# A change to a kernel

A Trainium2 kernel in raw Bass. Each change is traced through the code before it is run; then its result is given, and at the end why.

## The inputs

From the reference program:

~~~python
D_MODEL = 1024
BATCH = 1
SEQ = 512
DEPTH = 2
CTX_LEN = 256
GRID_W = 64
D_MIX = D_MODEL
ML_HEADS = 4
ML_DV = D_MIX // (2 * ML_HEADS)
ML_DK = ML_DV // 2
ML_CHUNK = 64
CONV_W = 5
NA_HEADS = 8
NA_DH = (D_MIX - ML_HEADS * ML_DV) // NA_HEADS
NA_WIN_H = 8
NA_WIN_W = 16
NA_QB = 16
NA_BAND_W = 2 * NA_WIN_W
ROPE_BASE = 10000.0
PEER_HEADS = 8
PEER_NKEYS = 128
PEER_EXPERTS = PEER_NKEYS * PEER_NKEYS
PEER_TOPK = 16
PEER_DKEY = 256
PEER_TB = 128
N_MOD = 6
ML_QK_W = 2 * ML_HEADS * ML_DK
ML_V_W = ML_HEADS * ML_DV
ML_G_W = 4 * ML_HEADS
NA_W = NA_HEADS * NA_DH
D_IN = ML_QK_W + 2 * ML_V_W + ML_G_W + 3 * NA_W
DEEPNORM_ALPHA = (2.0 * DEPTH) ** 0.25
DEEPNORM_BETA = (8.0 * DEPTH) ** -0.25
LN_EPS = 1e-5
kernel_name = 'hybrid_mlstm_natten_peer_dit'
_drawn_inputs = setup_inputs
def setup_inputs(seed: int = 0) -> dict:
    key = jax.random.key(seed)
    ks = jax.random.split(key, 20)
    f32 = jnp.float32
    def nrm(k, shape, scale):
        return scale * jax.random.normal(k, shape, f32)
    L = DEPTH
    gate_base = jnp.repeat(jnp.array([0.0, 3.0, 0.0, 3.0], f32), ML_HEADS)
    return {
        'x': nrm(ks[0], (BATCH, SEQ, D_MODEL), 1.0),
        'c': nrm(ks[1], (BATCH, D_MODEL), 1.0),
        'ctx': nrm(ks[2], (BATCH, CTX_LEN, D_MODEL), 1.0),
        'c_ctx': nrm(ks[3], (D_MODEL,), 1.0),
        'ada_w': nrm(ks[4], (L, D_MODEL, N_MOD * D_MODEL), D_MODEL ** -0.5),
        'ada_b': nrm(ks[5], (L, N_MOD * D_MODEL), 0.02),
        'w_in': nrm(ks[6], (L, D_MODEL, D_IN), D_MODEL ** -0.5),
        'b_gate': gate_base + nrm(ks[7], (L, ML_G_W), 0.1),
        'conv_w': nrm(ks[8], (L, CONV_W, ML_QK_W), CONV_W ** -0.5),
        'ml_norm_w': 1.0 + nrm(ks[9], (L, ML_V_W), 0.1),
        'na_rpb': nrm(ks[10], (L, NA_HEADS, 2 * NA_WIN_H - 1, 2 * NA_WIN_W - 1), 0.1),
        'w_out': nrm(ks[11], (L, D_MIX, D_MODEL), DEEPNORM_BETA * D_MIX ** -0.5),
        'ln1_w': 1.0 + nrm(ks[12], (L, D_MODEL), 0.1),
        'ln1_b': nrm(ks[13], (L, D_MODEL), 0.02),
        'peer_wq': nrm(ks[14], (L, D_MODEL, PEER_HEADS * PEER_DKEY), D_MODEL ** -0.5),
        'peer_keys': nrm(ks[15], (L, PEER_HEADS, 2, PEER_NKEYS, PEER_DKEY // 2), (PEER_DKEY // 2) ** -0.5),
        'peer_up': nrm(ks[16], (L, PEER_EXPERTS, D_MODEL), D_MODEL ** -0.5),
        'peer_down': nrm(ks[17], (L, PEER_EXPERTS, D_MODEL), DEEPNORM_BETA),
        'ln2_w': 1.0 + nrm(ks[18], (L, D_MODEL), 0.1),
        'ln2_b': nrm(ks[19], (L, D_MODEL), 0.02),
    }
def setup_inputs(seed=0):
    import zlib
    import numpy as np
    out = dict(_drawn_inputs(seed))
    spreads = {}
    factors = {'na_rpb': 4.967}
    for name, (base, spread) in spreads.items():
        noise = np.random.default_rng([zlib.crc32(name.encode()), seed]).standard_normal(out[name].shape)
        drawn = base * np.exp(spread * noise) if base else spread * noise
        out[name] = jnp.asarray(drawn.astype(out[name].dtype))
    for name, factor in factors.items():
        out[name] = (out[name] * factor).astype(out[name].dtype)
    return out
~~~

## The kernel

This version passes the check below. Parts that the changes do not touch are left out, as marked.

~~~python
from contextlib import ExitStack
import numpy as np
import concourse.bass as bass
from concourse import mybir
F32 = mybir.dt.float32
U32 = mybir.dt.uint32
BF16 = mybir.dt.bfloat16
ALU = mybir.AluOpType
ACT = mybir.ActivationFunctionType
AX = mybir.AxisListType
P = 128
D = 1024
KD = D // P
L = 2
CTX, SEQ = 256, 512
NT, NCT = (CTX + SEQ) // P, CTX // P
T = CTX + SEQ
GRID_W = 64
ROWS = SEQ // GRID_W
MLH, DV, DK = 4, 128, 64
NAH, DH = 8, 64
QB, BAND, WIN = 16, 32, 16
NBAND = GRID_W // QB
BAND_LO = [min(max(b * QB - WIN // 2, 0), GRID_W - BAND) for b in range(NBAND)]
LOC = ROWS * BAND
N_MOD = 6
SH1, SC1, G1, SH2, SC2, G2 = range(N_MOD)
D_IN = 3088
COL_ML, COL_V, COL_O, COL_G, COL_NQ, COL_NK, COL_NV = 0, 512, 1024, 1536, 1552, 2064, 2576
PH, NKEY, TOPK = 8, 128, 16
NEXP = NKEY * NKEY
ALPHA = (2.0 * L) ** 0.25
EPS = 1e-5
LOWEST = -3.0e38
MASKED = -1.0e30
# ... lines 36 to 41 stand in the diff
    p = np.arange(P)
    c[:, C_ID:C_ID + P] = np.eye(P)
    for m in range(P):
        if m % DK < DK // 2:
# ... lines 46 to 64 left out
    def __init__(self, eng, sem, token=None):
        self.eng, self.sem, self.token, self.n = eng, sem, token, 0
    def link(self, ins):
        self.n += 1
        ins.then_inc(self.sem, 1)
        self.eng.wait_ge(self.sem, self.n)
        return ins
# ... lines 72 to 75 left out
def proj_jobs(l):
    q_ctx = l < L - 1
    jobs = []
    for k in range(KD):
# ... lines 80 to 102 left out
OFF_F = [sum(6 - m for m in range(i)) * P for i in range(6)]
# ... lines 104 to 107 left out
def at_b(i, j):
    if i < NCT:
        return OFF_B[i] + ((j - NCT) * P if j >= NCT else 4 * P + j * P)
    return OFF_B[i] + (j - NCT) * P
def b_sources(j):
    return list(range(j, NCT)) if j < NCT else [0, 1] + list(range(j, NT))
def tile_spans(l):
    return [(0, 1), (1, 2), (2, NT - 1), (NT - 1, NT)] if l < L - 1 else [(0, NT - NCT - 1), (NT - NCT - 1, NT - NCT)]
def attention_jobs(l):
    return [(b, h) for b in range(NBAND + (NCT if l < L - 1 else 0)) for h in range(NAH)]
SCORE_SLOTS = 3
OUT_BANK = (3, 6)
# ... lines 120 to 137 left out
def build(nc, xin, cT, consts, ada_w, ada_b, w_in, wg, bg, convw, ml_norm_w, bias, w_out, ln1, wqT, keysT,
          updown, ln2, mod_d, negm_d, out):
    with ExitStack() as ctx:
        def sb(name, shape, dt=F32):
# ... lines 142 to 151 stand in the diff
        iota = CN[:, C_IOTA:C_IOTA + TOPK]
        class Region:
            def __init__(self, at=0):
                self.at = at
            def __call__(self, *shape):
                n = int(np.prod(shape))
                v = arena[:, self.at:self.at + n]
                self.at += n
                assert self.at <= ARENA_W, self.at
                if len(shape) == 2:
                    return v.rearrange("p (a b) -> p a b", a=shape[0])
                if len(shape) == 3:
# ... lines 164 to 172 stand in the diff
        nk = r(4, T)
        vband_at = r.at
        vband = r(2 * NBAND + NCT, 512)
        vml_at = r.at
# ... lines 177 to 181 left out
        r = Region(mixer_top)
        uT = r(KD, T)
        wch = r(3, KD, P)
        wtok_at = r.at
        wtok = r(2, KD, 512)
        wgs = r(KD, 16)
# ... lines 188 to 191 left out
        proj_top = r.at
        r = Region(sigo_at)
        raw = r(2, 776)
        ysil = r(2, 512)
        assert r.at <= sigo_at + NT * 512
        r = Region(vml_at)
        cvs = r(2, 776)
        rt = r(2, 512)
# ... lines 200 to 205 stand in the diff
        mixT = r(KD, T)
        mixT_end = r.at
        assert 2 * N_BLK <= mixT_end - mixer_top
        H = r(NT, 512)
# ... lines 210 to 217 left out
        WD2 = [r(2, N_BLK), Region(mixer_top)(2, N_BLK)]
# ... lines 219 to 223 left out
        prob = r(SCORE_SLOTS, 512)
        probT = r(2, 512)
        nmax = r(SCORE_SLOTS)
        rsum = r(SCORE_SLOTS)
# ... lines 228 to 234 stand in the diff
        wk_flat = wk.rearrange("p k n -> p (k n)")
        sc2r, sh2r = r(D), r(D)
        keys_at = r.at
        u = r(D)
        u_next = r(D)
        uTs = r(KD, P)
        g2r = r(D)
        ln2r = r(2, D)
        junk = r(D)
# ... lines 244 to 265 left out
        ring = r(RING, 2 * D)
        keys = Region(keys_at)(2 * PH, NKEY)
        assert keys_at + 2 * PH * NKEY <= mixer_top
        r = Region(mixT_end)
        ln1r = r(2, D)
        wq_slots = [r(D)]
        assert r.at <= heads_top
        r = Region(heads_top)
        wo = r(KD, D)
        assert r.at <= wd_at + 2 * N_BLK
        g1r = r(2, D)
        tmp = r(2, D)
        wq_slots += [r(D), r(D)]
# ... lines 279 to 281 left out
        ps = [ctx.enter_context(nc.psum_tensor(f"ps{i}", [P, 512], F32)) for i in range(8)]
        sems = {}
        def sem(name):
            if name not in sems:
                sems[name] = ctx.enter_context(nc.semaphore(name))
            return sems[name]
# ... lines 288 to 295 left out
        def reset(e, who, scope, ch=None):
            if who == "dve":
                for name, x in sems.items():
                    if name.startswith(scope):
                        ins = e.sem_clear(x)
                ch.link(ins)
# ... lines 302 to 323 stand in the diff
            for l in range(L):
                jobs = proj_jobs(l)
                e.dma_start(wgs[:], wg[l]).then_inc(sem("L.small_loaded"), 16)
                e.dma_start(bgs[0:8, :], bg[l]).then_inc(sem("L.small_loaded"), 16)
                e.dma_start(convs[:], convw[l]).then_inc(sem("L.small_loaded"), 16)
                e.dma_start(cosr, consts[:, C_COS:C_COS + SEQ]).then_inc(sem("L.rotary_loaded"), 16)
                e.dma_start(sinr, consts[:, C_SIN:C_SIN + SEQ]).then_inc(sem("L.rotary_loaded"), 16)
# ... lines 331 to 345 left out
                e.wait_ge(sem("L.proj_mm"), last_job(jobs, "X"))
# ... lines 347 to 349 left out
                last = {w: max(ordinals(jobs)[n] for n, j in enumerate(jobs) if j[0] == "B" and j[1] >= NCT and j[3] == w) for w in "va"}
                e.wait_ge(sem("L.proj_evac_v"), last["v"])
                e.wait_ge(sem("L.proj_evac_a"), last["a"])
                for b in range(NBAND):
                    for q in range(P // BAND):
                        at = (q % 2) * GRID_W + BAND_LO[b]
                        e.dma_start(vband[q * BAND:(q + 1) * BAND, 2 * b:2 * b + 2, :],
                                    vlat[at:at + BAND, q // 2:NT - NCT:2, :]).then_inc(sem("L.bands_placed"), 16)
                meet(e, "sp")
                e.dma_start(nwrow, ml_norm_w[l:l + 1, :].to_broadcast([P, 512])).then_inc(sem("L.nw_loaded"), 16)
                for h in range(MLH):
                    if h >= 2:
                        e.wait_ge(sem("L.decay_ready"), (h - 1) * NT)
                    for d in range(2):
                        e.dma_start(negm[:, h % 2, d, :], negm_d[l, d, h:h + 1, :].to_broadcast([P, T])).then_inc(sem(f"L.negm_loaded{h % 2}"), 16)
                e.dma_start(masks.rearrange("p a b -> p (a b)"), consts[:, C_MASK:C_MASK + NBAND * LOC]).then_inc(sem("L.masks_loaded"), 16)
                for n in range(2 * NBAND):
                    if n == 2:
                        e.wait_ge(sem("L.num_ready"), MLH * (NT - (0 if l < L - 1 else NCT)))
                        e.dma_start(wo[:], w_out[l].rearrange("(k p) n -> p k n", p=P)).then_inc(sem("L.wo_loaded"), 16)
                    if n >= 2:
                        e.wait_ge(sem("L.bias_used"), 4 * (n - 1))
# ... lines 372 to 377 stand in the diff
                e.dma_start(keys[:], keysT[l]).then_inc(sem("L.keys_loaded"), 16)
                for c in range(2 * PH):
                    if c >= len(wq_slots):
                        e.wait_ge(sem("L.wk_mm"), 2 * (c - len(wq_slots) + 1))
                    e.dma_start(wq_slots[c % len(wq_slots)], wqT[l, c * P:(c + 1) * P, :]).then_inc(sem(f"L.wq_loaded{c % len(wq_slots)}"), 16)
                    if c == 0:
                        e.dma_start(ln1r[:].rearrange("p a b -> p (a b)"), ln1[l:l + 1, :].to_broadcast([P, 2 * D])).then_inc(sem("L.row1_loaded"), 16)
                    if c == 2:
                        if l < L - 1:
                            mod_row(g1r[:, 1], 1, G1, "L.row1_loaded")
                        mod_row(sc2r, cnd, SC2, "L.u_rows_loaded")
                        mod_row(sh2r, cnd, SH2, "L.u_rows_loaded")
                meet(e, "sp")
                mod_row(g2r, cnd, G2, "L.row2_loaded")
                e.dma_start(ln2r[:].rearrange("p a b -> p (a b)"), ln2[l:l + 1, :].to_broadcast([P, 2 * D])).then_inc(sem("L.row2_loaded"), 16)
                if l < L - 1:
                    e.wait_ge(sem("L.u_ready"), NCT)
                    mod_row(sc2r, 1, SC2, "L.u_rows_changed")
                    mod_row(sh2r, 1, SH2, "L.u_rows_changed")
                    e.wait_ge(sem("L.acc_free"), NCT + 1)
                    mod_row(g2r, 1, G2, "L.g_row_changed")
# ... lines 399 to 401 left out
            for t in range(NT - NCT):
                e.wait_ge(sem("L.tile_done"), t + 1)
                e.dma_start(out[0, t * P:(t + 1) * P, :], X[:, NCT + t, :]).then_inc(sem("out_stored"), 16)
# ... lines 405 to 424 stand in the diff
                q_ctx = l < L - 1
                t0 = 0 if q_ctx else NCT
                jobs = proj_jobs(l)
                count = {"v": 0, "a": 0}
                freed = []
# ... lines 430 to 441 stand in the diff
                        tiles = range(NCT, NT) if part == "x" else range(NCT)
                        for a, t in enumerate(tiles):
                            mm = e.transpose(bank[:, a * P:(a + 1) * P], X[:, t, i * P:(i + 1) * P], ident)
                    elif kind == "G":
# ... lines 446 to 449 left out
                        for k in range(KD):
                            mm = e.matmul(bank[0:8, 0:width], wgs[:, k, 8 * i:8 * i + 8], uT[:, k, cols], start=(k == 0), stop=(k == KD - 1))
                    elif kind in "MQK":
                        c = i + {"M": 0, "Q": 4, "K": 8}[kind]
                        e.wait_ge(sem(f"L.wch_loaded{c % 3}"), 16 * (c // 3 + 1))
                        for k in range(KD):
                            mm = e.matmul(bank[:, 0:width], wch[:, c % 3, k, :], uT[:, k, cols], start=(k == 0), stop=(k == KD - 1))
                    elif kind == "R":
                        e.wait_ge(sem("L.silu_done"), i + 1)
                        mm = e.matmul(bank[:], rot, ysil[:, i % 2, :], start=True, stop=True)
                    elif kind == "X":
                        e.wait_ge(sem("L.gates_done"), 1)
                        for a, g in enumerate((gF, gB, eF, eB)):
                            for t in range(NT):
                                o = (a * NT + t) * 8
                                mm = e.transpose(bank[:, o:o + 8], g[:, t * P:(t + 1) * P], ident[0:8, 0:8])
                    elif kind in "VO":
# ... lines 467 to 469 left out
                        for k in range(KD):
                            mm = e.matmul(bank[:], uT[:, k, i * P:(i + 1) * P], wtok[:, s, k, :], start=(k == 0), stop=(k == KD - 1))
                    else:
                        if i == NCT:
                            e.wait_ge(sem("L.wtok_loaded0"), 32)
# ... lines 475 to 480 stand in the diff
                    if m >= 2:
                        e.wait_ge(sem("L.w_ready"), m - 1)
                    kk = mlqk[o:o + DK, 2 + h // 2, i * P:(i + 1) * P]
                    mm = e.matmul(ps[m % 2][:], kk, mlqk[o:o + DK, h // 2, CTX:T], start=True, stop=True)
                    if i < NCT and q_ctx:
                        mm = e.matmul(ps[2 + m % 2][:, 0:CTX], kk, mlqk[o:o + DK, h // 2, 0:CTX], start=True, stop=True)
                    mm.then_inc(sem("L.s_ready"), 1)
                def head_sums(h, j):
# ... lines 489 to 493 left out
                    bank = ps[4 + m % 2]
                    for d, src, at in ((0, list(range(j + 1)), at_f), (1, b_sources(j), at_b)):
                        for i in src:
                            mm = e.matmul(bank[:, d * (DV + 1):(d + 1) * (DV + 1)], WD2[h % 2][:, d, at(i, j):at(i, j) + P],
                                          vml[:, i, h, :], start=(i == src[0]), stop=(i == src[-1]))
                    mm.then_inc(sem("L.num_ready"), 1)
# ... lines 500 to 506 left out
                def scores(n):
# ... lines 508 to 510 left out
                    bank = ps[n % SCORE_SLOTS]
                    o, c = (h % 2) * DH, h // 2
                    q = nq[o:o + DH, c, CTX + b * P:CTX + (b + 1) * P] if b < NBAND else nq[o:o + DH, c, (b - NBAND) * P:(b - NBAND + 1) * P]
                    if b < NBAND:
                        kb = nk[o:o + DH, c, CTX:T].rearrange("p (r w) -> p r w", w=GRID_W)[:, :, BAND_LO[b]:BAND_LO[b] + BAND]
                        e.matmul(bank[:, 0:LOC], q, kb, start=True, stop=True)
                    e.matmul(bank[:, LOC:512], q, nk[o:o + DH, c, 0:CTX], start=True, stop=True).then_inc(sem("L.s_att"), 1)
                def turn(n):
# ... lines 519 to 524 left out
                    for a in range(0 if att[n][0] < NBAND else 2, 4):
                        mm = e.transpose(ps[4 + n % 2][:, a * P:(a + 1) * P], prob[:, n % SCORE_SLOTS, a * P:(a + 1) * P], ident)
                    mm.then_inc(sem("L.pT_mm"), 1)
                def values(n):
# ... lines 529 to 533 left out
                    for a in range(first, 4):
                        vt = 2 * b + a if a < 2 else 2 * NBAND + a - 2
                        mm = e.matmul(ps[OUT_BANK[n % 2]][:, 0:P], vband[:, vt, (h // 2) * P:(h // 2 + 1) * P],
                                      probT[:, n % 2, a * P:(a + 1) * P], start=(a == first), stop=(a == 3))
                    mm.then_inc(sem("L.o_mm"), 1)
                def turn_mlstm(k):
# ... lines 540 to 542 left out
                    for h in range(MLH):
                        mm = e.transpose(ps[7][:, h * P:(h + 1) * P], H[:, t0 + k, h * P:(h + 1) * P], ident)
                    mm.then_inc(sem("L.mlT"), 1)
# ... lines 546 to 557 left out
                for t in range(t0, NT):
# ... lines 559 to 561 left out
                    for hf in range(2):
                        for k in range(KD):
                            mm = e.matmul(ps[2 * (m % 2) + hf][:], mixT[:, k, t * P:(t + 1) * P], wo[:, k, hf * 512:(hf + 1) * 512],
                                          start=(k == 0), stop=(k == KD - 1))
                    mm.then_inc(sem("L.y_ready"), 1)
                    for c in key_chunks(m, NT - t0):
# ... lines 568 to 570 left out
                        for j in range(2):
# ... lines 572 to 574 left out
                            for k in range(4):
                                mm = e.matmul(ps[4 + n % 4][:, k * P:(k + 1) * P], wq_slots[c % len(wq_slots)][:, (4 * j + k) * P:(4 * j + k + 1) * P],
                                              keys[:, c, :], start=True, stop=True)
                            mm.then_inc(sem("L.wk_mm"), 1)
                meet(e, "pe")
                nt = NT - t0
                def turn_u(t):
                    e.wait_ge(sem("L.u_ready"), t + 1)
                    for k in range(KD):
                        mm = e.transpose(ps[4 + k // 4][:, (k % 4) * P:(k % 4 + 1) * P], u_next[:, k * P:(k + 1) * P], ident)
                    mm.then_inc(sem("L.uT_mm"), 1)
                def key_scores(unit, h, lead):
                    if lead < 2 or unit >= 1:
                        e.wait_ge(sem("L.route_read"), unit + 2 - lead)
                    bank = ps[2 + (unit % 2 if lead == 2 else 0)]
                    for k in range(KD):
                        mm = e.matmul(bank[:, 0:2 * NKEY], uTs[:, k, :], wk_flat[:, bass.ds(h * (2 * NKEY) + k * (2 * PH * NKEY), 2 * NKEY)],
                                      start=(k == 0), stop=(k == KD - 1))
                    mm.then_inc(sem("L.key_mm"), 1)
                def weigh(n, k):
                    e.wait_ge(sem("L.diag_ready"), n + (k + 1))
                    for hf in range(2):
                        mm = e.matmul(ps[hf][:], diag[:, k % 2, :], ring[:, k % RING, D + hf * 512:D + (hf + 1) * 512],
                                      start=False, stop=False, skip_group_check=True)
                    mm.then_inc(sem("L.slot_done"), 1)
                def tile(t, more):
                    e.wait_ge(sem("L.acc_free"), t + 1)
                    for hf in range(2):
                        e.matmul(ps[hf][:], zero, ln2r[:, 0, 0:512], start=True, stop=False, skip_group_check=True)
# ... lines 604 to 617 left out
                    for hf in range(2):
                        mm = e.matmul(ps[hf][:], zero, ln2r[:, 0, 0:512], start=False, stop=True, skip_group_check=True)
                    mm.then_inc(sem("L.acc_ready"), 1)
# ... lines 621 to 632 left out
                if l < L - 1:
                    meet(e, "pe")
                    reset(e, "pe", "L.")
        @block.scalar
# ... lines 637 to 643 stand in the diff
                t0 = 0 if q_ctx else NCT
                jobs = proj_jobs(l)
                n_conv = [0]
                def silu(c):
# ... lines 648 to 650 left out
                    if q_ctx or c >= 2:
                        e.activation(mlqk[:, c, 0:CTX], cvs[:, c % 2, 0:CTX], ACT.Silu).then_inc(sem("L.silu_ctx"), 1)
                    e.activation(ysil[:, c % 2, :], cvs[:, c % 2, 260:772], ACT.Silu).then_inc(sem("L.silu_done"), 1)
                done = 0
# ... lines 655 to 661 stand in the diff
                        e.wait_ge(sem("L.conv_done"), i - 1)
                    if kind in "VO":
                        e.wait_ge(sem("L.rope_done"), 4)
# ... lines 665 to 672 stand in the diff
                        ins = e.activation((li, lf)[i][:, tc], bank[0:8, 0:width], ACT.Identity, bias=bgs[0:8, i:i + 1])
                    elif kind == "M":
                        at = 262 if part == "x" else 2
                        ins = e.activation(raw[:, i % 2, at:at + width], bank[:, 0:width], ACT.Copy)
                    elif kind == "Q":
                        if part == "x":
                            ins = e.activation(nq[:, i, CTX:T].rearrange("p (b r c) -> p r b c", b=NBAND, r=ROWS),
                                               bank[:, :].rearrange("p (r b c) -> p r b c", r=ROWS, b=NBAND), ACT.Copy, scale=DH ** -0.5)
                        else:
                            ins = e.activation(nq[:, i, 0:CTX], bank[:, 0:CTX], ACT.Copy, scale=DH ** -0.5)
                    elif kind == "K":
                        ins = e.activation(nk[:, i, tc], bank[:, 0:width], ACT.Copy)
                    elif kind == "V":
                        ins = e.activation(vml[:, i, :, 0:DV], bank[:, :].rearrange("p (h d) -> p h d", h=MLH), ACT.Copy)
                    elif kind == "O":
                        ins = e.activation(sigo[:, i, :], bank[:], ACT.Sigmoid)
                    elif kind == "B":
                        ins = e.activation(vlat[:, i - NCT, :] if i >= NCT else vband[:, 2 * NBAND + i, :], bank[:], ACT.Copy)
                    ins.then_inc(sem("L.proj_evac_a"), 1)
                    done += 1
                    if kind == "G" and i == 1 and part == "c":
                        e.wait_ge(sem("L.proj_evac_a"), done)
                        ch.link(e.activation(lnl, lf, ACT.Abs))
                        ch.link(e.activation(lnl, lnl, ACT.Exp, scale=-1.0))
                        e.activation(lnl, lnl, ACT.Ln, bias=1.0).then_inc(sem("L.ln_done"), 1)
                        e.wait_ge(sem("L.negm_ready"), 2)
                        ch.link(e.activation(eF, eF, ACT.Exp, scale=-1.0))
                        e.activation(eB, eB, ACT.Exp, scale=-1.0).then_inc(sem("L.gates_done"), 1)
# ... lines 701 to 706 left out
                for h in range(MLH):
                    for i in range(NT):
# ... lines 709 to 717 left out
                        if fs < NT:
                            ins = e.activation(WD[:, 0, at_f(i, fs):at_f(i, fs) + (NT - fs) * P], nm[:, 0, fs * P:T], ACT.Exp, bias=gf)
                        n = SEQ if i < NCT else (i - NCT) * P
                        if n:
                            ins = e.activation(WD[:, 1, OFF_B[i]:OFF_B[i] + n], nm[:, 1, CTX:CTX + n], ACT.Exp, bias=gb)
                        if q_ctx and 0 < i < NCT:
                            ins = e.activation(WD[:, 1, OFF_B[i] + SEQ:OFF_B[i] + SEQ + i * P], nm[:, 1, 0:i * P], ACT.Exp, bias=gb)
# ... lines 725 to 727 left out
                e.activation(rstd[:, t0 * MLH:], stat[:, t0 * MLH:, 1], ACT.Sqrt, bias=epsc[:, 0:1]).then_inc(sem("L.hsd"), 1)
                att = attention_jobs(l)
                e.wait_ge(sem("L.bands_placed"), 16 * BAND_DMAS)
                for n in range(len(att) + TURN_LAG):
# ... lines 732 to 740 left out
                    if n >= TURN_LAG:
# ... lines 742 to 746 left out
                        e.activation(probT[:, m % 2, a0:512], ps[4 + m % 2][:, a0:512], ACT.Copy).then_inc(sem("L.pT_ready"), 1)
                    k = mlstm_tile_at(n, 5, NT - t0)
                    if k is not None:
                        t = t0 + k
                        e.wait_ge(sem("L.mlT"), k + 1)
                        e.activation(mixT[:, 0:MLH, t * P:(t + 1) * P], ps[7][:, :].rearrange("p (h t) -> p h t", h=MLH), ACT.Copy).then_inc(sem("L.mlT_evac"), 1)
                meet(e, "act")
                for t in range(t0, NT):
                    e.wait_ge(sem("L.var1"), t - t0 + 1)
                    e.activation(sd[:, 0:1], mv[:, 1:2], ACT.Sqrt, bias=epsc[:, 0:1]).then_inc(sem("L.sd1"), 1)
                    for c in key_chunks(t - t0, NT - t0):
                        for j in range(2):
                            n = 2 * c + j
                            e.wait_ge(sem("L.wk_mm"), n + 1)
                            e.activation(wk[:, 4 * j:4 * j + 4, c * NKEY:(c + 1) * NKEY], ps[4 + n % 4][:, :].rearrange("p (k n) -> p k n", k=4), ACT.Copy).then_inc(sem("L.wk_evac"), 1)
                meet(e, "act")
                nt = NT - t0
                def keep_uT(t):
# ... lines 765 to 768 left out
                    for j in range(2):
                        ins = e.activation(uTs[:, 4 * j:4 * j + 4, :], ps[4 + j][:, :].rearrange("p (k n) -> p k n", k=4), ACT.Copy)
# ... lines 771 to 781 left out
                def tile(t, more):
# ... lines 783 to 789 left out
                    e.activation(sd2[:, 0:1], mv2[:, 1:2], ACT.Sqrt, bias=epsc[:, 0:1]).then_inc(sem("L.sd2"), 1)
                e.wait_ge(sem("L.uT_mm"), 1)
                for j in range(2):
                    ins = e.activation(uTs[:, 4 * j:4 * j + 4, :], ps[4 + j][:, :].rearrange("p (k n) -> p k n", k=4), ACT.Copy)
# ... lines 794 to 804 left out
                    reset(e, "act", "L.")
        @block.gpsimd
        def _(e):
            e.memset(epsc[:], EPS).then_inc(sem("eps_set"), 1)
# ... lines 809 to 814 stand in the diff
                    e.wait_ge(sem(f"L.bias_loaded{n % 2}"), 16 * (n // 2 + 1))
                    for q in range(4):
                        ins = e.tensor_tensor(biasb[:, n % 2, q, :], biasb[:, n % 2, q, :], masks[:, n // 2, :], ALU.add)
# ... lines 818 to 820 left out
                nt = NT - (0 if q_ctx else NCT)
                e.sem_inc(sem("L.slot_done"), RING)
                with e.Fori(0, nt * PH) as un:
                    for k in range(TOPK):
# ... lines 825 to 829 left out
                        e.indirect_dma_start(ring[:, k % RING, :], None, updown,
                                             bass.IndirectOffsetOnAxis(ap=idx16[:, k:k + 1], axis=0)).then_inc(sem(f"rows{k % RING}"), 16)
                if l < L - 1:
                    meet(e, "pool")
                    reset(e, "pool", "L.")
        @block.vector
# ... lines 836 to 850 stand in the diff
                t0 = 0 if q_ctx else NCT
                jobs = proj_jobs(l)
                for a in range(2):
                    for c0, c1 in ((0, 2), (258, 262), (774, 776)):
                        ins = e.memset(raw[:, a, c0:c1], 0.0)
                ch.link(ins)
                evac_no = ordinals(jobs)
                def conv(c):
# ... lines 859 to 865 left out
                    ch.link(e.tensor_scalar(cvb, raw[:, c % 2, lo:772], convs[:, c, 0:1], None, ALU.mult))
                    for w in range(1, 5):
                        ins = e.scalar_tensor_tensor(out=cvb, in0=raw[:, c % 2, lo + w:772 + w], scalar=convs[:, c, w:w + 1], in1=cvb, op0=ALU.mult, op1=ALU.add)
                        if w < 4:
                            ch.link(ins)
                    ins.then_inc(sem("L.conv_done"), 1)
                def gates():
                    e.wait_ge(sem("L.ln_done"), 1)
                    ch.link(e.scalar_tensor_tensor(out=lf, in0=lf, scalar=0.0, in1=lnl, op0=ALU.min, op1=ALU.subtract))
                    ch.link(e.memset(lnl, 1.0))
                    for g, F, nM, back in ((gF, eF, nMf, False), (gB, eB, nMb, True)):
                        parts = [(0, CTX), (CTX, T)] if back else [(0, T)]
                        for what, src, dst in (("sum", lf, F), ("max", g, cum)):
                            if what == "max":
                                ch.link(e.tensor_tensor(g, li, F, ALU.subtract))
                            start = 0.0
                            for a, b in parts:
                                v = [x[:, a:b][:, ::-1] if back else x[:, a:b] for x in (lnl if what == "sum" else src, src, dst)]
                                ops = (ALU.mult, ALU.add) if what == "sum" else (ALU.max, ALU.max)
                                ch.link(e.tensor_tensor_scan(v[2], v[0], v[1], start, *ops))
                                start = dst[:, a:a + 1] if back else None
                        ch.link(e.tensor_tensor(F, F, cum, ALU.add))
# ... lines 888 to 893 stand in the diff
                        gates()
                    if kind == "Q" and i == 0 and part == "x":
# ... lines 896 to 909 stand in the diff
                        e.wait_ge(sem("L.silu_done"), i + 1)
                        if i == 0:
                            e.wait_ge(sem("L.rotary_loaded"), 32)
                        e.tensor_tensor(rt[:, 0, :], ysil[:, i % 2, :], cosr, ALU.mult)
                        ch.link(e.tensor_tensor(rt[:, 1, :], bank[:], sinr, ALU.mult))
                        ch.link(e.tensor_tensor(mlqk[:, i, CTX:T], rt[:, 0, :], rt[:, 1, :], ALU.add))
# ... lines 916 to 918 left out
                    elif kind == "Q":
                        if part == "x":
                            ins = e.tensor_scalar(nq[:, i, CTX:T].rearrange("p (b r c) -> p r b c", b=NBAND, r=ROWS),
                                                  bank[:, :].rearrange("p (r b c) -> p r b c", r=ROWS, b=NBAND), DH ** -0.5, None, ALU.mult)
                        else:
                            ins = e.tensor_scalar(nq[:, i, 0:CTX], bank[:, 0:CTX], DH ** -0.5, None, ALU.mult)
                    elif kind == "K":
                        ins = e.tensor_copy(nk[:, i, tc], bank[:, 0:width])
                    elif kind == "V":
                        ins = e.tensor_copy(vml[:, i, :, 0:DV], bank[:, :].rearrange("p (h d) -> p h d", h=MLH))
                    else:
                        ins = e.tensor_copy(vlat[:, i - NCT, :] if i >= NCT else vband[:, 2 * NBAND + i, :], bank[:])
# ... lines 931 to 933 left out
                def args(h, i):
                    nm, WD = negm[:, h % 2], WD2[h % 2]
                    if i >= t0:
                        e.tensor_scalar(WD[:, 0, at_f(i, i):at_f(i, i) + P], nm[:, 0, i * P:(i + 1) * P], gc[:, 0, i, h:h + 1], 0.0, ALU.add, ALU.min)
                        e.tensor_scalar(WD[:, 1, at_b(i, i):at_b(i, i) + P], nm[:, 1, i * P:(i + 1) * P], gc[:, 1, i, 4 + h:5 + h], 0.0,
                                        ALU.add, ALU.min).then_inc(sem("L.arg_ready"), 1)
# ... lines 940 to 960 left out
                def head_rows(h, j):
                    m = h * (NT - t0) + j - t0
                    bank = ps[4 + m % 2]
# ... lines 964 to 987 left out
                def head_norm(t):
# ... lines 989 to 997 left out
                    e.tensor_tensor(H[:, t, :], H[:, t, :], sigo[:, t, :], ALU.mult).then_inc(sem("L.mlout"), 1)
                att = attention_jobs(l)
                e.wait_ge(sem("L.bands_placed"), 16 * BAND_DMAS)
                for n in range(len(att) + KEEP_LAG):
                    s = n % SCORE_SLOTS
                    if n < len(att):
# ... lines 1004 to 1008 left out
                        if b < NBAND:
                            half = 2 * b + h // 4
                            e.wait_ge(sem("L.bias_ready"), half + 1)
                            e.tensor_tensor(ps[s][:, 0:LOC], ps[s][:, 0:LOC], biasb[:, half % 2, h % 4, :], ALU.add).then_inc(sem("L.bias_used"), 1)
                            e.wait_ge(sem("L.bias_used"), n + 1)
                        e.tensor_reduce(nmax[:, s:s + 1], ps[s][:, a0:512], AX.X, ALU.max, negate=True).then_inc(sem("L.nmax_ready"), 1)
                    if 1 <= n <= len(att):
# ... lines 1016 to 1020 left out
                        e.tensor_scalar(prob[:, s, a0:512], prob[:, s, a0:512], rinv[:, s:s + 1], None, ALU.mult).then_inc(sem("L.p_ready"), 1)
# ... lines 1022 to 1024 left out
                    if n >= KEEP_LAG:
# ... lines 1026 to 1030 left out
                        if b < NBAND:
                            dst = mixT[o:o + DH, 4 + h // 2, CTX:T].rearrange("p (r w) -> p r w", w=GRID_W)[:, :, b * QB:(b + 1) * QB]
                            src = src.rearrange("p (r c) -> p r c", r=ROWS)
                        else:
                            dst = mixT[o:o + DH, 4 + h // 2, (b - NBAND) * P:(b - NBAND + 1) * P]
                        e.tensor_copy(dst, src).then_inc(sem("L.o_att"), 1)
# ... lines 1037 to 1058 left out
                if True:
# ... lines 1060 to 1126 left out
                    def make_diag(un, k):
                        e.wait_ge(sem("L.act_done"), un * UN + (k + 1))
                        e.wait_ge(sem("L.slot_done"), un * UN + (k - 1 + RING))
                        e.tensor_scalar(diag[:, k % 2, :], ident, acts[:, k:k + 1], gate_all[:, bass.ds(un * UN + k, 1)], ALU.mult, ALU.mult).then_inc(sem("L.diag_ready"), 1)
                    def unit(un, route_next):
                        lc.restart()
                        steps = route(un + LEAD) if route_next else iter(())
                        for k in range(TOPK):
                            e.wait_ge(sem(f"rows{k % RING}"), un * 32 + (32 * u_before + 16 * (k // RING + 1)))
                            e.tensor_tensor_reduce(prod[:, k % 2, :], ring[:, k % RING, 0:D], u, 1.0, 0.0, ALU.mult, ALU.add, dots[:, k:k + 1]).then_inc(sem("L.dot_done"), 1)
# ... lines 1137 to 1147 left out
                    def modulate(t):
# ... lines 1149 to 1151 left out
                        e.tensor_tensor(u_next, u_next, sh2r, ALU.add).then_inc(sem("L.u_ready"), 1)
# ... lines 1153 to 1190 left out
                    e.tensor_tensor(u_next, u_next, sh2r, ALU.add).then_inc(sem("L.u_ready"), 1)
# ... lines 1192 to 1257 left out
~~~

## The check

Each version is built for the chip and then run in the instruction-level simulator with its race detector on. The run must end, and the outputs must be finite and agree with the reference within bounds. A version can fail by a data race, a semaphore race, a deadlock, NaN or inf, wrong values, a read of memory that it has not written, or a refusal by the build. The simulator fills memory that was never written with NaN and refuses most reads of bytes that still belong to an earlier tile. The race detector takes semaphore waits and drains, with what follows from them, as order. Queue order serves between TensorE's matmuls and transposes, except in the row-tile case below; on another engine it does not order a compute instruction's write after an earlier compute instruction's read, whatever the distance. It also counts as data races, when nothing orders them, two engines on one PSUM bank and 32-partition quadrant, reads included; two matmuls from different row tiles of one tiling mode into one bank and quadrant; and two Pool instructions in which different Q7 cores both read or both write the same 16 partitions, the cores being counted from each operand's start partition. A wait on an engine's compute instruction covers its earlier compute instructions. Most reads of SBUF or PSUM bytes last written under another tensor's name are refused, padding included.

## Change 1, to the kernel above

~~~diff
--- before.py
+++ after.py
@@ -36,6 +36,20 @@
 RING = 8
 EXP_AT, NORM_AT = 11, 14
 LEAD = 2
+ADA_GROUP = 4 * 512
+ADA_GROUPS = L * N_MOD * D // ADA_GROUP
+ADA_PER_LAYER = ADA_GROUPS // L
+ADA_FIRST_JOB = 17
+ADA_STRIDE = KD + 1
+def ada_vectors(i):
+    return [(2 * i + g // 2, g % 2) for g in range(4)]
+def ada_after_job(n):
+    m = n - ADA_FIRST_JOB
+    group, k = 1 + m // ADA_STRIDE, m % ADA_STRIDE
+    return (group, k) if m >= 0 and group < ADA_GROUPS and k < KD else None
+def ada_closed_after(n):
+    m = n - ADA_FIRST_JOB
+    return 1 + m // ADA_STRIDE if m >= 0 and m % ADA_STRIDE == KD - 1 and 1 + m // ADA_STRIDE < ADA_GROUPS else None
 C_ID, C_ROT, C_TRI, C_IOTA, C_KEEP, C_MASK, C_COS, C_SIN, C_END = 0, 128, 256, 512, 528, 528, 1552, 2064, 2576
 def shape_constants():
     c = np.zeros((P, C_END), np.float32)
@@ -142,10 +156,13 @@
             return ctx.enter_context(nc.sbuf_tensor(name, shape, dt))
         X = sb("X", [P, NT, D])
         CN = sb("CN", [P, C_KEEP])
-        modcol = sb("modcol", [P, L, N_MOD * KD, 2])
+        modcol = sb("modcol", [P, L, 4, 4, 2])
         sT = sb("sT", [P, KD, 2])
+        sT32 = sb("sT32", [P, KD, 32])
+        one_sc1 = sb("one_sc1", [P, 1])
+        one_sc2 = sb("one_sc2", [P, 1])
         epsc = sb("epsc", [P, 1])
-        ARENA_W = 45900
+        ARENA_W = 46160
         arena = sb("arena", [P, ARENA_W])
         ident = CN[:, C_ID:C_ID + P]
         rot = CN[:, C_ROT:C_ROT + P]
@@ -164,9 +181,11 @@
                     return v.rearrange("p (a b c) -> p a b c", a=shape[0], b=shape[1])
                 return v
         r = Region()
-        adaw = r(3, KD, 512)
-        adab = r(L * N_MOD * D)
-        modrow = r(L * N_MOD * D)
+        adaw = r(KD // 2, 2, ADA_GROUP)
+        adab0 = r(512)
+        modrow0 = r(512)
+        def mod_scalar(l, v, i, cnd):
+            return modcol[:, l, 2 * v + i // 4, i % 4, cnd:cnd + 1]
         r = Region()
         mlqk = r(4, T)
         nq = r(4, T)
@@ -200,6 +219,9 @@
         assert r.at <= vml_at + NT * MLH * (DV + 1)
         r = Region(wtok_at + KD * 512)
         li, lf, lnl, cum = [r(T)[0:8, :] for _ in range(4)]
+        adak = [Region(proj_top)(ADA_GROUP), Region(ARENA_W - 512 - ADA_GROUP)(ADA_GROUP)]
+        adab1 = Region(ARENA_W - 512)(512)
+        modrow1 = Region(vml_at - 512)(512)
         r = Region(vband_at)
         gF, gB, eF, eB, nMf, nMb = [r(T)[0:8, :] for _ in range(6)]
         r = Region(mixer_top)
@@ -228,7 +250,7 @@
         rinv = r(SCORE_SLOTS)
         masks = r(NBAND, LOC)
         vlat_at = r.at - NBAND * LOC - (NT - NCT) * 512
-        assert vlat_at >= proj_top
+        assert proj_top + ADA_GROUP <= vlat_at and vlat_at + (NT - NCT) * 512 <= ARENA_W - 512 - ADA_GROUP
         vlat = Region(vlat_at)(NT - NCT, 512)
         r = Region()
         wk = r(KD, 2 * PH * NKEY)
@@ -302,22 +324,19 @@
             meet(e, who)
         block = ctx.enter_context(nc.Block())
         cond_of = [0] * NCT + [1] * (NT - NCT)
-        mod_v = modrow.rearrange("p (l n) -> p l n", l=L)
+        mod_to = mod_d.rearrange("l c (i g n) -> l c i g n", i=ADA_PER_LAYER, g=4)
+        bias_of = ada_b.rearrange("l (i g n) -> l i g n", i=ADA_PER_LAYER, g=4)
+        STORED_GROUPS = [n for n in range(1, ADA_GROUPS) if n % ADA_PER_LAYER]
+        BANKS = [7, 8]
         @block.sync
         def _(e):
             e.dma_start(sT[:], cT).then_inc(sem("c_loaded"), 16)
-            e.dma_start(adab[0:2, :], ada_b.rearrange("(o l) n -> o (l n)", o=1).to_broadcast([2, L * N_MOD * D])).then_inc(sem("adab_loaded"), 16)
-            for n in range(24):
-                if n >= 3:
-                    e.wait_ge(sem("mod_mm"), n - 2)
-                e.dma_start(adaw[:, n % 3], ada_w[n // 12].rearrange("(k p) n -> p k n", p=P)[:, :, (n % 12) * 512:(n % 12 + 1) * 512]).then_inc(sem(f"adaw_loaded{n % 3}"), 16)
-                if n == 2:
-                    e.dma_start(CN[:], consts[:, 0:C_KEEP]).then_inc(sem("const_loaded"), 16)
-                    e.dma_start(X[:], xin.rearrange("(t p) d -> p t d", p=P)).then_inc(sem("x_loaded"), 16)
-            e.wait_ge(sem("mod_row"), 24)
-            for l in range(L):
-                e.dma_start(mod_d[l], mod_v[0:2, l, :]).then_inc(sem("mod_stored"), 16)
-            e.wait_ge(sem("mod_stored"), 16 * L)
+            for g in range(4):
+                e.dma_start(adab0[32 * g:32 * g + 32, :], bias_of[0, 0, g:g + 1, :].to_broadcast([32, 512])).then_inc(sem("adab0_loaded"), 16)
+            for n in range(KD // 2):
+                e.dma_start(adaw[:, n], ada_w[0].rearrange("(k p) n -> p k n", p=P)[:, 2 * n:2 * n + 2, 0:ADA_GROUP]).then_inc(sem(f"adaw_loaded{n}"), 16)
+            e.dma_start(CN[:], consts[:, 0:C_KEEP]).then_inc(sem("const_loaded"), 16)
+            e.dma_start(X[:], xin.rearrange("(t p) d -> p t d", p=P)).then_inc(sem("x_loaded"), 16)
             e.wait_ge(sem("x_loaded"), 16)
             e.wait_ge(sem("const_loaded"), 16)
             meet(e, "sp")
@@ -372,6 +391,8 @@
                     e.dma_start(biasb[:, n % 2], bias[l, n // 2][:, 4 * (n % 2):4 * (n % 2) + 4, :]).then_inc(sem(f"L.bias_loaded{n % 2}"), 16)
                 meet(e, "sp")
                 cnd = 0 if l < L - 1 else 1
+                if l == 0:
+                    e.wait_ge(sem("mod_stored"), 64 * len(STORED_GROUPS))
                 def mod_row(dst, cnd, v, name):
                     e.dma_start(dst, mod_d[l, cnd:cnd + 1, v * D:(v + 1) * D].to_broadcast([P, D])).then_inc(sem(name), 16)
                 mod_row(g1r[:, cnd], cnd, G1, "L.row1_loaded")
@@ -405,20 +426,30 @@
             e.wait_ge(sem("out_stored"), 16 * (NT - NCT))
         @block.tensor
         def _(e):
+            def ada_columns(l, rows):
+                for cb in range(4):
+                    mm = e.transpose(ps[7][:, cb * P:(cb + 1) * P], rows[:, cb * P:(cb + 1) * P], ident)
+                mm.then_inc(sem("modcol_t"), 1)
+            def ada_slice(group, k):
+                m = (group - 1) * KD + k
+                e.wait_ge(sem(f"adak_loaded{m % 2}"), 16 * (m // 2 + 1))
+                if k == 0:
+                    e.wait_ge(sem("mod_row"), group)
+                    e.wait_ge(sem("modcol_kept"), (group - 1) // ADA_PER_LAYER + 1)
+                for g in range(4):
+                    mm = e.matmul(ps[7][32 * g:32 * g + 32, :], sT32[:, k, :], adak[m % 2][:, g * 512:(g + 1) * 512], start=(k == 0), stop=(k == KD - 1))
+                mm.then_inc(sem("adak_mm"), 1)
             e.wait_ge(sem("silu_c"), 1)
-            for n in range(24):
-                e.wait_ge(sem(f"adaw_loaded{n % 3}"), 16 * (n // 3 + 1))
-                if n >= 4:
-                    e.wait_ge(sem("mod_row"), n - 3)
-                for k in range(KD):
-                    mm = e.matmul(ps[n % 4][0:2, :], sT[:, k, :], adaw[:, n % 3, k, :], start=(k == 0), stop=(k == KD - 1))
-                mm.then_inc(sem("mod_mm"), 1)
-            e.wait_ge(sem("mod_row"), 24)
+            for n in range(KD // 2):
+                e.wait_ge(sem(f"adaw_loaded{n}"), 16)
+                for k in range(2):
+                    for g in range(4):
+                        mm = e.matmul(ps[7][32 * g:32 * g + 32, :], sT32[:, 2 * n + k, :], adaw[:, n, k, g * 512:(g + 1) * 512],
+                                      start=(n == 0 and k == 0), stop=(n == KD // 2 - 1 and k == 1))
+            mm.then_inc(sem("mod_mm"), 1)
+            e.wait_ge(sem("mod_row"), 1)
             e.wait_ge(sem("const_loaded"), 16)
-            for l in range(L):
-                for c in range(N_MOD * KD):
-                    mm = e.transpose(ps[4 + l][:, 2 * c:2 * c + 2], mod_v[0:2, l, c * P:(c + 1) * P], ident[0:2, 0:2])
-                mm.then_inc(sem("modcol_t"), 1)
+            ada_columns(0, modrow0)
             e.wait_ge(sem("x_loaded"), 16)
             meet(e, "pe")
             for l in range(L):
@@ -430,12 +461,12 @@
                 n_t = {"v": sum(j[0] == "T" and j[3] == "v" for j in jobs), "a": sum(j[0] == "T" and j[3] == "a" for j in jobs)}
                 chunk_no = -1
                 for n, (kind, i, part, ev) in enumerate(jobs):
-                    if n >= 8:
-                        w, val = freed[n - 8]
+                    if n >= BANKS[l]:
+                        w, val = freed[n - BANKS[l]]
                         e.wait_ge(sem(f"L.proj_evac_{w}"), val)
                     count[ev] += 1
                     freed.append((ev, count[ev]))
-                    bank = ps[n % 8]
+                    bank = ps[n % BANKS[l]]
                     cols = slice(CTX, T) if part == "x" else slice(0, CTX)
                     width = SEQ if part == "x" else CTX
                     if kind == "T":
@@ -475,6 +506,12 @@
                         for k in range(KD):
                             mm = e.matmul(bank[:], uT[:, k, i * P:(i + 1) * P], wtok[:, 0, k, :], start=(k == 0), stop=(k == KD - 1))
                     mm.then_inc(sem("L.proj_mm"), 1)
+                    if l == 0:
+                        if ada_after_job(n):
+                            ada_slice(*ada_after_job(n))
+                        if ada_closed_after(n - 1) == ADA_PER_LAYER:
+                            e.wait_ge(sem("mod_row"), ADA_PER_LAYER + 1)
+                            ada_columns(1, modrow1)
                 meet(e, "pe")
                 def head_scores(h, i):
                     m, o = h * NT + i, (h % 2) * DK
@@ -637,7 +674,8 @@
         def _(e):
             ch = Chain(e, sem("act_chain"))
             e.wait_ge(sem("c_loaded"), 16)
-            e.activation(sT[:], sT[:], ACT.Silu).then_inc(sem("silu_c"), 1)
+            e.wait_ge(sem("sT32_zero"), 1)
+            e.activation(sT32[:, :, 0:2], sT[:], ACT.Silu).then_inc(sem("silu_c"), 1)
             meet(e, "act")
             for l in range(L):
                 q_ctx = l < L - 1
@@ -655,7 +693,7 @@
                 for n, (kind, i, part, ev) in enumerate(jobs):
                     if ev != "a":
                         continue
-                    bank = ps[n % 8]
+                    bank = ps[n % BANKS[l]]
                     width = SEQ if part == "x" else CTX
                     tc = slice(CTX, T) if part == "x" else slice(0, CTX)
                     if kind == "M" and part == "x" and i >= 2:
@@ -665,8 +703,8 @@
                     e.wait_ge(sem("L.proj_mm"), n + 1)
                     if kind == "T":
                         cnd = 1 if part == "x" else 0
-                        ins = e.activation(uT[:, i, tc], bank[:, 0:width], ACT.Identity, scale=modcol[:, l, SC1 * KD + i, cnd:cnd + 1],
-                                           bias=modcol[:, l, SH1 * KD + i, cnd:cnd + 1])
+                        ins = e.activation(uT[:, i, tc], bank[:, 0:width], ACT.Identity, scale=mod_scalar(l, SC1, i, cnd),
+                                           bias=mod_scalar(l, SH1, i, cnd))
                     elif kind == "G":
                         if i == 0 and part == "x":
                             e.wait_ge(sem("L.small_loaded"), 48)
@@ -809,6 +847,23 @@
             meet(e, "pool")
             for l in range(L):
                 q_ctx = l < L - 1
+                if l == 0:
+                    for group in range(1, ADA_GROUPS):
+                        al, i = group // ADA_PER_LAYER, group % ADA_PER_LAYER
+                        if group >= 2:
+                            e.wait_ge(sem("mod_row"), group)
+                        for g in range(4):
+                            e.dma_start(adab1[32 * g:32 * g + 32, :], bias_of[al, i, g:g + 1, :].to_broadcast([32, 512])).then_inc(sem("adab1_loaded"), 16)
+                        for k in range(KD):
+                            m = (group - 1) * KD + k
+                            if m >= 2:
+                                e.wait_ge(sem("adak_mm"), m - 1)
+                            e.dma_start(adak[m % 2], ada_w[al, k * P:(k + 1) * P, i * ADA_GROUP:(i + 1) * ADA_GROUP]).then_inc(sem(f"adak_loaded{m % 2}"), 16)
+                        if i:
+                            e.wait_ge(sem("mod_row"), group + 1)
+                            for g in range(4):
+                                e.dma_start(mod_to[al, :, i, g, :], modrow1[32 * g:32 * g + 2, :]).then_inc(sem("mod_stored"), 16)
+                    e.wait_ge(sem("mod_stored"), 64 * len(STORED_GROUPS))
                 meet(e, "pool")
                 e.wait_ge(sem("L.masks_loaded"), 16)
                 for n in range(2 * NBAND):
@@ -836,15 +891,26 @@
         def _(e):
             ch = Chain(e, sem("dve_chain"))
             lc = Chain(e, sem("dve_loop_chain"), sem("dve_restarts"))
-            e.wait_ge(sem("adab_loaded"), 16)
-            for n in range(24):
-                e.wait_ge(sem("mod_mm"), n + 1)
-                one = 1.0 if (n % 12) // 2 in (SC1, SC2) else 0.0
-                e.scalar_tensor_tensor(out=modrow[0:2, n * 512:(n + 1) * 512], in0=ps[n % 4][0:2, :], scalar=one,
-                                       in1=adab[0:2, n * 512:(n + 1) * 512], op0=ALU.add, op1=ALU.add).then_inc(sem("mod_row"), 1)
-            e.wait_ge(sem("modcol_t"), L)
-            for l in range(L):
-                e.tensor_copy(modcol[:, l].rearrange("p a b -> p (a b)"), ps[4 + l][:, 0:2 * N_MOD * KD])
+            e.memset(sT32[:], 0.0).then_inc(sem("sT32_zero"), 1)
+            e.memset(one_sc1[0:64, :], 0.0)
+            e.memset(one_sc1[64:P, :], 1.0)
+            e.memset(one_sc2[0:64, :], 1.0)
+            ch.link(e.memset(one_sc2[64:P, :], 0.0))
+            def ada_row(group, dst, bias_row):
+                i = group % ADA_PER_LAYER
+                if SC1 // 2 == i or SC2 // 2 == i:
+                    one = one_sc1 if SC1 // 2 == i else one_sc2
+                    ins = e.scalar_tensor_tensor(out=dst, in0=ps[7][:], scalar=one[:, 0:1], in1=bias_row, op0=ALU.add, op1=ALU.add)
+                else:
+                    ins = e.tensor_tensor(dst, ps[7][:], bias_row, ALU.add)
+                ins.then_inc(sem("mod_row"), 1)
+            def ada_keep(l):
+                e.wait_ge(sem("modcol_t"), l + 1)
+                e.tensor_copy(modcol[:, l], ps[7][:].rearrange("p (cb g r) -> p g cb r", cb=4, g=4)[:, :, :, 0:2]).then_inc(sem("modcol_kept"), 1)
+            e.wait_ge(sem("adab0_loaded"), 64)
+            e.wait_ge(sem("mod_mm"), 1)
+            ada_row(0, modrow0, adab0)
+            ada_keep(0)
             meet(e, "dve")
             for l in range(L):
                 q_ctx = l < L - 1
@@ -888,6 +954,18 @@
                         e.tensor_scalar(nM, cum, -1.0, None, ALU.mult).then_inc(sem("L.negm_ready"), 1)
                         e.wait_ge(sem("L.negm_ready"), 2 if back else 1)
                 for n, (kind, i, part, ev) in enumerate(jobs):
+                    if l == 0:
+                        group = ada_closed_after(n - 1)
+                        if group is not None:
+                            e.wait_ge(sem("adab1_loaded"), 64 * group)
+                            e.wait_ge(sem("adak_mm"), KD * group)
+                            if group >= 2:
+                                e.wait_ge(sem("mod_stored"), 64 * sum(x < group for x in STORED_GROUPS))
+                            if group == ADA_PER_LAYER + 1:
+                                e.wait_ge(sem("modcol_t"), 2)
+                            ada_row(group, modrow1, adab1)
+                        if ada_closed_after(n - 2) == ADA_PER_LAYER:
+                            ada_keep(1)
                     if kind == "M" and part == "x" and i >= 1:
                         conv(i - 1)
                     if kind == "M" and part == "x" and i == 0:
@@ -896,14 +974,14 @@
                         conv(3)
                     if ev != "v":
                         continue
-                    bank = ps[n % 8]
+                    bank = ps[n % BANKS[l]]
                     width = SEQ if part == "x" else CTX
                     tc = slice(CTX, T) if part == "x" else slice(0, CTX)
                     if kind in "VB":
                         e.wait_ge(sem("L.rope_done"), 4)
                     e.wait_ge(sem("L.proj_mm"), n + 1)
                     if kind == "T":
-                        ins = e.tensor_scalar(uT[:, i, tc], bank[:, 0:width], modcol[:, l, SC1 * KD + i, 1:2], modcol[:, l, SH1 * KD + i, 1:2], ALU.mult, ALU.add)
+                        ins = e.tensor_scalar(uT[:, i, tc], bank[:, 0:width], mod_scalar(l, SC1, i, 1), mod_scalar(l, SH1, i, 1), ALU.mult, ALU.add)
                     elif kind == "X":
                         ins = e.tensor_copy(gcol, bank[:, 0:4 * NT * 8])
                     elif kind == "R":
~~~

### Trace

1. Hunks in order.
   - Constants: `ADA_GROUP` 2048, `ADA_GROUPS` 6, `ADA_PER_LAYER` 3, first job 17, stride 9; `ada_after_job`, `ada_closed_after`.
   - Tensors: `modcol` reshaped; `sT32`, `one_sc1`, `one_sc2` added; the arena grows by 260 words.
   - Arena: `adaw`, `adab0`, `modrow0` at 0; `adak[0]` at `proj_top`; `adak[1]` and `adab1` at the arena's end; `modrow1` at `vml_at - 512`; new `vlat` assert.
   - Sync: only group 0 is loaded up front; `mod_stored` is awaited later in layer 0.
   - PE: `ada_slice` and `ada_columns` on bank 7; projection jobs rotate over `BANKS[l]` = 7 or 8.
   - ACT: Silu into `sT32`, `mod_scalar`, bank rotation.
   - Pool: loads of groups 1 to 5 and stores from `modrow1`.
   - DVE: `ada_row`, `ada_keep`, rows inserted into the job loop, bank rotation.

2. Schedule. Group 1 has m=0..7, jobs 17..24, closed after 24, so DVE forms its row at n=25. Group 3 is at jobs 35..42; its row is at n=43, the PE transposes follow job 43, and `ada_keep(1)` is at n=44. Group 5 is at jobs 53..60, with its row at n=61. Are there that many jobs? `proj_jobs` is partly left out. The kinds in the bodies suggest 16 T, 4 G, 8 M, 16 Q and K, 4 R, 1 X and 18 V, O, B, that is 67. The row then has a job 61 to attach to.

3. PE bank 7. In layer 0 the jobs use banks 0..6, so bank 7 belongs to the ada work. Each slice makes four matmuls into partitions 32g..32g+31, with full K and distinct column tiles. The Trainium skill (PSUM) makes the zero region bank × quadrant, so the four `start` flags do not clear each other. Group g at k=0 waits `mod_row` ≥ g, so the previous row has been read. Group 4 also waits `modcol_kept` ≥ (3//3)+1 = 2, so the layer 1 columns have been copied out. The bank handoff closes.

4. Could the waits lock? DVE at n=25 waits `adak_mm` ≥ 8, which PE reaches after job 24; for its bank job 24 needs only job 17's evacuation. At n=43 DVE waits 24; PE then waits `mod_row` 4, which DVE gives with no further PE work. At n=44 DVE waits `modcol_t` 2, already issued by PE after job 43. Pool refills slice m after `adak_mm` ≥ m-1, the release of m-2. Nothing printed forms a cycle.

5. Semaphore counts. `adab1_loaded` gains 64 per group, awaited as 64·group; the next load of `adab1` waits `mod_row` ≥ group, after the previous row consumed it. `STORED_GROUPS` is [1,2,4,5], each adding 64. DVE waits 64 before row 2, 128 before rows 3 and 4, and 192 before row 5. Each wait is a full total of what has been issued, so no partial completions fill it. Before row 4, `modcol_t` ≥ 2 also guards the PE reads of row 3. `modrow1` reuse among ada rows closes.

6. Values. In group i=0, g=2,3 is SC1, on partitions 64..127, matching `one_sc1`. In i=2, g=0,1 is SC2, partitions 0..63, matching `one_sc2`. Columns after transpose are cb·128 + 32g + r; the copy picks r=0,1 into [g, cb, r], and `mod_scalar` reads `2*v + i//4, i%4`. These agree. Rows 2..31 of a quadrant come from the zeros memset into `sT32`, so the transposes read written, finite data. The memset precedes Silu through `sT32_zero`. The `one_sc` memsets end in a `ch.link`, which covers the earlier ones.

7. Arena neighbours. `adak[0]`, `vlat` and `adak[1]` are kept apart by the assert. Later users of these regions, such as `masks` and the biases, come after `meet`, which Pool joins only after `mod_stored` ≥ 256. That side closes. `adaw`, `adab0` and `modrow0` are dead before the first meet.

8. `modrow1 = Region(vml_at - 512)(512)`. What lies there? `vband = r(2 * NBAND + NCT, 512)` is 10 tiles ending at `vml_at`, so `modrow1` is exactly `vband[:, 9, :]`. The gate arrays from `vband_at` take 6·768 = 4608 words, tiles 0..8, so they miss it. The band DMAs write tiles 0..7 only. But the B evacuation writes `vband[:, 2 * NBAND + i, :]` for context tiles, and i=1 is tile 9. In layer 0 that job exists, since `prob` of the bands reads context values.

9. Correction to the last reason in step 8: the reader is `values(n)`, with `vt = 2 * NBAND + a - 2`; for a=3 it is tile 9, so B i=1 must write it in every layer.

10. Does anything order that write with the last `modrow1` use? DVE writes row 5 at n=61; Pool waits `mod_row` ≥ 6, then issues four DMAs reading `modrow1[32 * g:32 * g + 2, :]`. The only waits for their end, `mod_stored` ≥ 256, are Pool's before its meet and the sync queue's much later. The B writer's waits are `L.proj_mm` ≥ n+1, and on DVE also `L.rope_done` ≥ 4. PE before that job waits `L.proj_evac_*` of job n-7 and `wtok_loaded0`; no `mod_stored` appears there. ACT's branch is the same `activation(... vband ...)` with no further wait.

11. Does job order rescue it? The wait `if i == NCT: wtok_loaded0 32` indicates that latents 2..5 come first and context 0, 1 after, placing i=1 near the last job, about 66, after row 5 at 61. Then the copy overwrites bytes that the store DMAs may still be reading. If ACT does the job, even DVE's row write is unordered with it. If instead B i=1 came before job 61, row 5 would overwrite the kept value tile. No placement makes the two uses disjoint and ordered through the lines printed, short of a wait in left-out lines, and the evacuation branches are printed around the write.

12. Remaining operands: `to_broadcast` loads at partitions 32g, memsets at 0 and 64, and one PSUM input per DVE row are all legal. No hardware rule is broken.

13. Weighing: handoffs of bank 7, `adak` and `adab1` close. The unclosed access is the context value tile 1 write into `modrow1`'s bytes against the group 5 store DMAs. It exists on every schedule as an unordered pair, and the race detector works from order, not timing. The forecast is a data race in layer 0's projection stage.

Verdict before the run: it fails with a data race (chance of passing: 16 in 100).

### Result

The version failed with a data race.

~~~text
RaceCondition: Single-core race (core 0)
WRITE(arena) without proper synchronization with prior op READ(arena) that updates mod_stored to 208, but this WRITE only waited on mod_stored >= 192. The prior op is SDMA packets on SWDGE queue 0 (qPoolDynamic) engines 0,1 (#72 on engine 0).
Prior Instruction I-7989 :  PL DMACopy wait:S[mod_row]>=6 out=[dt.float32@mod_rows_set+16384:[[6144, 2], [1, 512]]] in=[dt.float32@arena_set+13824:[[46160, 2], [1, 512]]] queue=qPoolDynamic mode=Copy oob_is_err=True cce_op=AluOpType.bypass single_packet=False ant_dge_precooked=False  update:S[mod_stored]+=16
Current Instruction I-5765 : ACT Activation wait:S[L.proj_mm]>=67 out=[dt.float32@arena_set+13824:[[46160, 128], [1, 512]]] in=[dt.float32@ps3_set:[[512, 128], [1, 512]], 0, 1, 0] func=ActivationFunctionType.Copy  update:S[L.proj_evac_a]++1
~~~

## Trying a fix

Steps 8 to 11 found it. I-5765, waiting `L.proj_mm` ≥ 67, evacuates job 66 on ACT: `vband[:, 9, :]`, word 13824, which is `modrow1`. I-7989 is a group 5 store raising `mod_stored` to 208; ACT inherits only 192. The writer needs all 256; relocation would need space the printed lines do not prove free.

~~~diff
--- before.py
+++ after.py
@@ -726,4 +726,6 @@
                         ins = e.activation(sigo[:, i, :], bank[:], ACT.Sigmoid)
                     elif kind == "B":
+                        if l == 0 and i == NCT - 1:
+                            e.wait_ge(sem("mod_stored"), 64 * len(STORED_GROUPS))
                         ins = e.activation(vlat[:, i - NCT, :] if i >= NCT else vband[:, 2 * NBAND + i, :], bank[:], ACT.Copy)
                     ins.then_inc(sem("L.proj_evac_a"), 1)
~~~

The wait for 256 puts every store's read before the copy, and those stores follow DVE's row 5, so both uses are ordered. They need `mod_row` 6, given at job 61 from slices after job 60, none of which needs job 66's evacuation, so no cycle appears. No other engine writes tile 9 in layer 0. The remaining risk is a later fault, such as an arena overlap in left-out lines, hidden by this one; the bank and slice handoffs printed close. Chance of passing: 87 in 100.

The patched version passed the check.

The run confirms that waiting for 256 before ACT's context tile 1 copy closes the reported race, and no later fault appeared; the patched version was not run on a chip. The patch cures the fault: all stored groups must land before their words are reused. It gives up the overlap of that copy with the stores. No other printed place needs the wait. The try's sentence that no other engine writes tile 9 in layer 0 holds only for the value tile: DVE's `ada_row` writes the same words as `modrow1`, and that write comes before the stores that the wait covers.

## Why change 1 failed

By the Trainium skill's DMA page, only the full completion count shows that all of a DMA's data has landed, and so that its source has been read. This decides the case: no wait of ACT reached the full total of the group 5 stores. Before the change, sync waited for `mod_stored` ≥ 16 * L ahead of its first `meet`, so no projection copy could meet a pending store. A chip could store value data as layer 1's SC2 and G2 rows; whether its timing ever does so is not run.

The trace in hindsight. The forecast was right. Steps 8 to 11 decided it. The message shows at least 67 jobs, the copy at n = 66, and ACT as its engine; the first two were inferred partly from left-out `proj_jobs` lines, and the engine was left open. Step 8's reason (`prob` reads context values) was false and step 9 corrected it: `values` reads tile 9. Step 11's "even DVE's row write is unordered with it" is neither confirmed nor refuted by the first run: the message names the store, not the row write. It credits ACT with `mod_stored` ≥ 192, a value that the printed code awaits explicitly only in DVE, just before row 5; how it reaches ACT is not shown. No DVE instruction stands between that wait and row 5, so if a signal from DVE carried the count to ACT, that signal put row 5 before the copy as well. The passing run of the patched version turned up no failure from the bank 7 and `adak` handoffs.

To carry over. When a staging row is placed by address inside a reused arena, work out which tile owns those words, and check that the tile's next writer is ordered, by its own wait or through another engine's, after the full completion count of every DMA that reads the row.
